# A change to a kernel

A Trainium2 kernel in Tile. Each change is traced through the code before it is run; then its result is given, and at the end why.

## The inputs

From the reference program:

~~~python
D_MODEL = 1024
BATCH = 1
SEQ = 1024
DEPTH = 1
N_META = 16
CHUNK = 64
PAD_FRONT = CHUNK - N_META
N_BRANCH = 3
BRANCH_WIDTH = D_MODEL
NORM_EPS = 1e-6
DT_MIN = 0.001
DT_MAX = 0.1
SSD_HEAD_DIM = 64
SSD_HEADS = BRANCH_WIDTH // SSD_HEAD_DIM
SSD_WIDTH = SSD_HEADS * SSD_HEAD_DIM
SSD_GROUPS = 2
SSD_STATE = 128
SSD_CONV = 4
SSD_XBC = SSD_WIDTH + 2 * SSD_GROUPS * SSD_STATE
SC_WIDTH = BRANCH_WIDTH
SC_CONV = 3
DN_HEAD_DIM = 128
DN_HEADS = BRANCH_WIDTH // DN_HEAD_DIM
DN_WIDTH = DN_HEADS * DN_HEAD_DIM
DN_CONV = 4
IN_SIZES = (
    SSD_WIDTH,
    SSD_XBC,
    SSD_HEADS,
    SC_WIDTH,
    SC_WIDTH,
    SC_WIDTH,
    SC_WIDTH,
    3 * DN_WIDTH,
    DN_WIDTH,
    DN_HEADS,
    DN_HEADS,
    N_BRANCH * D_MODEL,
)
IN_WIDTH = sum(IN_SIZES)
kernel_name = "hybrid_ssd_shortconv_gdn_block"
_first_inputs = setup_inputs
_narrow_inputs = setup_inputs
~~~

The reference program's inputs, by name, type and shape:

~~~text
x: float32 [1, 1024, 1024]
meta_tokens: float32 [16, 1024]
norm_pre: float32 [1, 1024]
norm_post: float32 [1, 1024]
w_in: float32 [1, 1024, 13856]
ssd_conv_w: float32 [1, 4, 1536]
ssd_conv_b: float32 [1, 1536]
ssd_dt_bias: float32 [1, 16]
ssd_a_log: float32 [1, 16]
ssd_d: float32 [1, 16]
ssd_norm: float32 [1, 1024]
sc_conv_w: float32 [1, 3, 1024]
dn_conv_w: float32 [1, 4, 3072]
dn_dt_bias: float32 [1, 8]
dn_a_log: float32 [1, 8]
dn_norm: float32 [1, 128]
w_branch: float32 [1, 3, 1024, 1024]
w_out: float32 [1, 1024, 1024]
~~~

## The kernel

This version passes the check below. Parts that the changes do not touch are left out, as marked.

~~~python
from contextlib import ExitStack
import concourse.bass as bass
import concourse.tile as tile
from concourse import mybir
from concourse.masks import make_identity
from concourse._compat import with_exitstack
F32 = mybir.dt.float32
F32R = mybir.dt.float32r
F16 = mybir.dt.float16
AF = mybir.ActivationFunctionType
ALU = mybir.AluOpType
PSUM = bass.MemoryType.PSUM
DRAM = bass.MemoryType.DRAM
P = 128
D = 1024
KT = D // P
SEQ = 1024
META = 16
TK = META + SEQ
HALO = 4
XO, XW = 48, 1088
HALF = 512
EPS = 1e-6
NCH = 1 + SEQ // P
C_SZ, C_SX, C_SB, C_SC, C_DT = 0, 1024, 2048, 2304, 2560
C_CB, C_CC, C_CH, C_CG = 2576, 3600, 4624, 5648
C_Q, C_K, C_V, C_DZ = 6672, 7696, 8720, 9744
C_DB, C_DA, C_G = 10768, 10776, 10784
SSD_H, DN_H = 16, 8
NDEC = SSD_H + DN_H
NSM = NDEC + DN_H
LEVELS = 7
PS_DENSE, PS_MIX = 3, 4
ORDER = (2, 1, 0)
HK = KT // 2
GAPS = {"sm": 1.0, 8: 2.3, 7: 2.0, 6: 1.75, 5: 1.45, "s0": 2.0, "sd": 2.4, "sx": 2.0, "sg": 2.0, "sl": 2.6}
class Block:
    def __init__(self, i, l, n, t0, c0):
        self.i, self.l, self.n, self.t0, self.c0 = i, l, n, t0, c0
        self.w = l * n
        self.toks = slice(t0, t0 + l * n)
        self.outs = slice(t0 - META, t0 - META + l * n)
        self.chunks = slice(c0, c0 + n)
        self.levels = l.bit_length() - 1
    def tok(self, j):
        return slice(self.t0 + j * self.l, self.t0 + (j + 1) * self.l)
    def out(self, j):
        return slice(self.t0 - META + j * self.l, self.t0 - META + (j + 1) * self.l)
    def col(self, j):
        return slice(j * self.l, (j + 1) * self.l)
    def split(self, ap):
        return ap.rearrange("p (c f) -> p c f", c=self.n)
# ... lines 53 to 55 left out
BLOCKS = (B0, B1, B2)
BIG = (B1, B2)
def three(t0):
    n = TK - t0
    b = n // 6 * 2
    return [(t0, n - 2 * b), (t0 + n - 2 * b, b), (t0 + n - b, b)]
TWO = [(META, HALF), (META + HALF, HALF)]
# ... lines 63 to 68 left out
):
    nc = tc.nc
    V, A, GP, PE, DMA = nc.vector, nc.scalar, nc.gpsimd, nc.tensor, nc.sync
    w_in, w_branch, w_out = w_in[0], w_branch[0], w_out[0]
    x, out = x[0], out[0]
    def hand_pool(name, bufs=1, **kw):
        st = ExitStack()
        return st.enter_context(tc.tile_pool(name=name, bufs=bufs, reuse_waits="tile", **kw)), st
    pers = ctx.enter_context(tc.tile_pool(name="pers", bufs=1))
# ... lines 78 to 81 left out
    dram = ctx.enter_context(tc.tile_pool(name="dram", bufs=1, space=DRAM))
    def mt(name):
        return psm.tile([P, 512], F32, tag="m", name=name)
    y_sd = [dram.tile([P, SEQ], F32, name=f"y_sd{i}") for i in range(KT)]
    cum_d = dram.tile([NDEC, TK], F32, name="cum_d")
    OPS = ("11", "n21", "t2", "t3", "t1", "t4", "22")
    opd = {s: {o: dram.tile([P, HK, HALF], F32, name=f"{s}_{o}") for o in OPS}
           for s in ("x", "dn", "sc", "sd", "wo")}
    conv = {(i, j): dram.tile([P, HK, HALF], F32, name=f"conv{i}{j}") for i in range(2) for j in range(2)}
    def quarters(s, i, j):
        return [opd[s][n] for n in {(0, 0): ("11",), (0, 1): ("t1", "t3"), (1, 0): ("n21",), (1, 1): ("22",)}[i, j]]
    def background(eng, *args, **kw):
        tc.keep_in_program_order(eng.dma_start(*args, **kw))
    def sums(s, straight=None):
        o = dict(opd[s], **(straight or {}))
        for dst, a, b in (("t1", None, "11"), ("t3", None, "22"), ("t2", "t1", "22"), ("t4", "t2", "n21")):
            if a:
                background(GP, o[dst], o[a])
                yield 0
            background(GP, o[dst], o[b], accum_op=ALU.add, max_dma_last_dim=2048)
            yield 0
    rin_d = [dram.tile([1, SEQ], F32, name=f"rin_d{g}") for g in range(2)]
    ident = pers.tile([P, P], F32, name="ident")
    make_identity(nc, ident)
    eps = pers.tile([P, 1], F32, name="eps")
    V.memset(eps, EPS)
    warm = pers.tile([P, 1], F32, name="warm")
    A.activation(warm, eps, AF.Sqrt)
    snw = pers.tile([P, KT], F32, name="snw")
    nsnw = pers.tile([P, KT], F32, name="nsnw")
    xh, xl = (xp.tile([P, KT, XW], F32R, name=n, align_bytes=256)[:, :, XO:XO + TK] for n in ("xh", "xl"))
    jobs, raws, splits = [], {}, {}
    def load_raw(i):
        if i < len(jobs) and i not in raws:
            raw = wp.tile([P, KT, P], F32, tag="wraw", name=f"raw{i}")
            DMA.dma_start(raw, jobs[i][0].rearrange("(k p) f -> p k f", p=P))
            raws[i] = raw
    def split(i):
        if i < len(jobs) and i not in splits:
            load_raw(i)
            w = wp.tile([P, 2, KT, P], F32R, tag="w", name=f"w{i}")
            wh, wl = w[:, 0], w[:, 1]
            A.copy(wh, raws[i])
            V.tensor_tensor(wl, raws[i], wh.bitcast(F32), ALU.subtract)
            splits[i] = (wh, wl)
    def run_jobs(i0, i1):
        for i in range(i0, i1):
            split(i)
            load_raw(i + 1)
            w = splits.pop(i)
            for n, cost in enumerate(jobs[i][1](w)):
                if n == 10:
                    split(i + 1)
                    load_raw(i + 2)
                yield cost
    def dense(w, rh, rl, groups, use, m=P, name="d"):
        wh, wl = w
        for gi, (c0, n) in enumerate(groups):
            ps = psd.tile([P, 512], F32, tag="d", name=f"{name}{gi}")
# ... lines 141 to 149 left out
            yield 3 * n
    def weave(mix, n_dense, gap):
        i0 = weave.done
        weave.done = i0 + n_dense
# ... lines 154 to 163 left out
        for _ in stream:
# ... lines 165 to 168 left out
    gain = pool.tile([P, D], F32, name="gain", tag="sca", bufs=1)
    ntile = (TK + P - 1) // P
    def norm_load(i):
        n = min(P, TK - i * P)
        xt = pool.tile([P, D], F32, name=f"xt{i}", tag="tm", bufs=3)
        if i == 0:
            DMA.dma_start(xt[META:], x[0:P - META, :])
            DMA.dma_start(xt[:META], meta)
            GP.dma_start(gain, norm_pre.broadcast_to([P, D]))
        else:
            DMA.dma_start(xt[:n], x[i * P - META:i * P - META + n, :])
        return xt, n
    def norm_tile(i, xt, n):
        sq = pool.tile([P, D], F32, name=f"sq{i}", tag="zT", bufs=2)
        rs = pool.tile([P, 1], F32, name=f"rs{i}", tag="rs", bufs=3)
# ... lines 184 to 199 left out
    identh = cst.tile([P, P], F16, name="identh")
    tri = cst.tile([P, P], F32, name="tri")
    masks = cst.tile([P, LEVELS, P], F16, name="masks")
    cols = cst.tile([P, 256], F32, name="cols")
    dcol = cst.tile([P, KT], F32, name="dcol")
    cmean = cst.tile([P, P], F32, name="cmean")
    cmeanr = cst.tile([P, P], F32R, name="cmeanr")
    eps2 = cst.tile([P, 1], F32, name="eps2")
    ndnw = cst.tile([P, 1], F32, name="ndnw")
    def constants():
# ... lines 210 to 213 left out
        GP.affine_select(out=tri, in_=tri, pattern=[[1, P]], compare_op=ALU.is_ge, fill=0.0, base=0,
                         channel_multiplier=-1)
        V.tensor_copy(identh, ident)
        for n in range(LEVELS):
            m = 1 << n
            nb = P // (2 * m)
            mk0 = pool.tile([P, P], F32, tag="R", name=f"mk{n}", bufs=2)
# ... lines 221 to 230 left out
        rows0 = pool.tile([P, P], F32, tag="vn", name="rows0", bufs=2)
        rows1 = pool.tile([P, P], F32, tag="vn", name="rows1", bufs=2)
# ... lines 233 to 250 left out
    def dn_cw(k, t):
        c = k * 24 + t
        return cols[:, c:c + 1]
    def sc_cw(k, t):
        c = 96 + k * 8 + t
        return cols[:, c:c + 1]
    def sd_cw(k, t):
        c = 128 + k * 12 + t
        return cols[:, c:c + 1]
    def sd_cb(t):
        return cols[:, 176 + t:177 + t]
    dnw = cols[:, 196:197]
    dt_tm = cst.tile([P, NCH, SSD_H], F32, name="dt_tm")
    beta = cst.tile([P, NCH, DN_H], F32, name="beta")
    nbeta = cst.tile([P, NCH, DN_H], F32, name="nbeta")
    ncum = cst.tile([P, NCH, NDEC], F32, name="ncum")
    necum = cst.tile([P, NCH, NDEC], F32, name="necum")
    edec = cst.tile([P, NCH, NDEC], F32, name="edec")
    etot = cst.tile([P, NCH, NDEC], F32, name="etot")
    sm_parts = {}
    def scalars_load():
        wraw = pool.tile([P, KT, NSM], F32, name="smw", tag="AH128", bufs=2)
        for c0, o0, n in ((C_DT, 0, SSD_H), (C_DA, SSD_H, DN_H), (C_DB, NDEC, DN_H)):
            DMA.dma_start(wraw[:, :, o0:o0 + n], w_in[:, c0:c0 + n].rearrange("(k p) f -> p k f", p=P))
        bias = pool.tile([P, NSM], F32, name="smbias", tag="S", bufs=2)
# ... lines 276 to 278 left out
        alog = pool.tile([P, NDEC], F32, name="alog", tag="S", bufs=2)
        DMA.dma_start(alog[:, 0:SSD_H], ssd_a_log.broadcast_to([P, SSD_H]))
        DMA.dma_start(alog[:, SSD_H:NDEC], dn_a_log.broadcast_to([P, DN_H]))
        swa = pool.tile([P, KT, 2, NSM], F32R, name="swa", tag="XU128", bufs=2)
        swb = pool.tile([P, KT, 2, NSM], F32R, name="swb", tag="XU128", bufs=2)
# ... lines 284 to 287 left out
        sp = pool.tile([2 * NSM, TK], F32, name="sproj", tag="vT", bufs=1)
        add2 = pool.tile([2 * NSM, NSM], F32, name="add2", tag="vn", bufs=2)
        V.tensor_tensor(add2, ident[:2 * NSM, 0:NSM], ident[:2 * NSM, NSM:2 * NSM], ALU.add)
        sm_parts.update(bias=bias, alog=alog, sp=sp, add2=add2)
        def products():
            for gi, (c0, n) in enumerate(three(0)):
                o = psd.tile([P, 512], F32, tag="d", name=f"sm{gi}")[:2 * NSM, :n]
                for k in range(KT):
                    PE.matmul(o, lhsT=swa[:, k].rearrange("p a f -> p (a f)"), rhs=xh[:, k, c0:c0 + n],
                              start=k == 0, stop=False)
                    PE.matmul(o, lhsT=swb[:, k].rearrange("p a f -> p (a f)"), rhs=xl[:, k, c0:c0 + n],
                              start=False, stop=k == KT - 1)
                    if k < KT - 1:
                        yield 2 * n
                A.copy(sp[:, c0:c0 + n], o)
                yield 2 * n
        return products()
    def scalars():
        bias, alog, sp, add2 = (sm_parts[n] for n in ("bias", "alog", "sp", "add2"))
        def t(name, tag, dt=F32):
            return pool.tile([P, NCH, NDEC], dt, name=name, tag=tag + "128", bufs=2)
        ps = mt("smt")
# ... lines 310 to 313 left out
        v = pool.tile([P, NCH, NSM], F32, name="smv", tag="F128", bufs=2)
# ... lines 315 to 322 left out
        ea = pool.tile([P, NDEC], F32, name="smea", tag="vn", bufs=2)
        A.activation(e, vd, AF.Abs)
        A.activation(e, e, AF.Exp, scale=-1.0)
# ... lines 326 to 365 left out
    def big(name, tag, bufs, n=TK):
        return pool.tile([P, n], F32, name=name, tag=tag, bufs=bufs)
    def tmp(name, n=TK + HALO):
        return pool.tile([P, n], F32, name=name, tag="t", bufs=5)
    def tmaj(name):
        return pool.tile([P, NCH, P], F32, name=name, tag="tm", bufs=3)
    def sq_mat(b, name, tag, bufs, dt=F32):
        return pool.tile([b.l, b.n, b.l], dt, name=f"{name}_{b.i}", tag=f"{tag}{b.l}", bufs=bufs)
    def conv_job(cw, dst, t0, name, bias=None):
        def go(w):
            raw = tmp(name + "raw")
# ... lines 377 to 391 left out
        return go
    def act_job(dst, name, fn=AF.Silu):
        def go(w):
            yield from dense(w, xh, xl, TWO,
                             lambda o, c0, n: A.activation(dst[:, c0 - META:c0 - META + n], o, fn), name=name)
        return go
    def lazy(col, fn):
        jobs.append((w_in[:, col:col + P], fn))
    def cum_row(hd, name):
        r = tmp(name)
        DMA.dma_start(r[:, :TK], cum_d[hd:hd + 1, :].broadcast_to([P, TK]))
        return r
    def decay(row, hd, b, name):
        f = sq_mat(b, name, "F", 2)
        V.tensor_tensor(f, b.split(row[:b.l, b.toks]), ncum[:b.l, b.chunks, hd:hd + 1].broadcast_to([b.l, b.n, b.l]),
                        ALU.add)
        GP.affine_select(out=f, in_=f, pattern=[[0, b.n], [1, b.l]], compare_op=ALU.is_ge, fill=-30000.0, base=0,
                         channel_multiplier=-1)
        A.activation(f, f, AF.Exp)
        return f
    def to_tm(src, b, name, t0=0):
        ps = mt(f"{name}{b.i}")
        for j in range(b.n):
            tk = b.tok(j)
            PE.transpose(ps[:b.l, j * P:(j + 1) * P], src[:, tk.start - t0:tk.stop - t0], ident)
        return ps[:b.l, :b.n * P].rearrange("p (c f) -> p c f", f=P)
    def dn_jobs(h, tiles):
        n = f"dn{h}"
        def k(w):
            kq = tiles["kq"] = pool.tile([P, 2, TK], F32, name=n + "kq", tag="kq", bufs=2)
            tiles["k"], tiles["q"] = kq[:, 0, :], kq[:, 1, META:]
            yield from conv_job(lambda i: dn_cw(i, 8 + h), tiles["k"], 0, n + "k")(w)
        def q(w):
            yield from conv_job(lambda i: dn_cw(i, h), tiles["q"], META, n + "q")(w)
        def z(w):
            tiles["z"] = big(n + "z", "zT", 2, SEQ)
            yield from act_job(tiles["z"], n + "z")(w)
        def v(w):
            tiles["v"] = big(n + "v", "vT", 1)
            yield from conv_job(lambda i: dn_cw(i, 16 + h), tiles["v"], 0, n + "v")(w)
        lazy(C_K + h * P, k)
        lazy(C_Q + h * P, q)
        lazy(C_DZ + h * P, z)
        lazy(C_V + h * P, v)
    def dn_mix(h, tiles):
        qT, kT, vT, zT = (tiles[c] for c in "qkvz")
# ... lines 438 to 443 left out
        rn = pool.tile([P, NCH], F32, name=n + "rn", tag="rn", bufs=2)
# ... lines 445 to 453 left out
        A.activation(rn, rn, AF.Sqrt, bias=eps)
# ... lines 455 to 471 left out
        PT, Y, AH, AL, XU = {}, {}, {}, {}, {}
        def idb(b):
            return identh[:b.l, None, :b.l].broadcast_to([b.l, b.n, b.l])
        for b in BLOCKS:
# ... lines 476 to 499 left out
            XU[b] = pool.tile([b.l, 2 * b.w + b.l], F16, name=f"{n}XU{b.i}", tag=f"XU{b.l}", bufs=2)
            yield 1500
        def U(b):
            return b.split(XU[b][:, 0:b.w])
        def X(b):
            return b.split(XU[b][:, b.w:2 * b.w])
        def parity(ap, m, odd):
            return ap.rearrange("p (q h i) -> p q h i", h=2, i=m)[:, :, odd, :]
        def both(b, m):
            pair = XU[b][:, 0:2 * (b.w + m)].rearrange("p (u r) -> p u r", u=2)[:, :, 0:b.w]
            return pair.rearrange("p u (q h i) -> p u q h i", h=2, i=m)[:, :, :, 0, :]
        def masked(b, lv):
            c = sq_mat(b, f"{n}C{lv}", "C", 4, F16)
            V.tensor_tensor(c, AH[b], masks[:b.l, lv:lv + 1, :b.l].broadcast_to([b.l, b.n, b.l]), ALU.mult)
            return c
        C = {b: masked(b, 0) for b in BLOCKS}
# ... lines 516 to 523 left out
        for lv in range(1, LEVELS):
            m = 1 << lv
            todo = [b for b in BLOCKS if lv < b.levels]
            Z = {}
            bank = None
            for b in todo:
# ... lines 530 to 533 left out
                for j in range(b.n):
                    PE.matmul(pz[:, j * b.l // 2:(j + 1) * b.l // 2], lhsT=C[b][:, j, :],
                              rhs=parity(U(b)[:, j, :], m, 0), start=True, stop=True)
                z = Z[b] = sq_mat(b, f"{n}Z{lv}", "Z", 2, F16)
                zf = z.rearrange("p c l -> p (c l)")
                GP.memset(parity(zf, m, 1), 0.0)
                A.copy(parity(zf, m, 0), pz.rearrange("p (q i) -> p q i", i=m))
                if lv + 1 < b.levels:
                    C[b] = masked(b, lv + 1)
            yield 2000
            for b in todo:
                hw = b.w // 2
                pux = mt(f"{n}u{lv}_{b.i}")
                for u in range(2):
                    for j in range(b.n):
                        o = pux[:b.l, u * hw + j * b.l // 2:u * hw + (j + 1) * b.l // 2]
                        lhs, rhs = (X(b), Z[b]) if u == 0 else (Z[b], X(b))
                        PE.matmul(o, lhsT=lhs[:, j, :], rhs=parity(rhs[:, j, :], m, u), start=True, stop=True)
                xu = both(b, m)
                V.tensor_tensor(xu, pux[:b.l, :b.w].rearrange("p (u q i) -> p u q i", u=2, i=m), xu, ALU.add)
            yield 2200
        E = {}
        for b in BLOCKS:
            pr = mt(f"{n}e{b.i}")
            for j in range(b.n):
                PE.matmul(pr[:b.l, b.col(j)], lhsT=AH[b][:, j, :], rhs=U(b)[:, j, :], start=True, stop=False)
                PE.matmul(pr[:b.l, b.col(j)], lhsT=AL[b][:, j, :], rhs=U(b)[:, j, :], start=False, stop=True)
            iu = sq_mat(b, n + "iu", "C", 4, F16)
            V.tensor_tensor(iu, idb(b), U(b), ALU.subtract)
            E[b] = sq_mat(b, n + "E", "Z", 2, F16)
            V.tensor_tensor(E[b], b.split(pr[:b.l, :b.w]), iu, ALU.add)
        yield 2000
        for b in BLOCKS:
            py = mt(f"{n}y{b.i}")
            for j in range(b.n):
                PE.matmul(py[:b.l, b.col(j)], lhsT=E[b][:, j, :], rhs=X(b)[:, j, :], start=True, stop=True)
            Y[b] = sq_mat(b, n + "Y", "Y", 2)
            V.tensor_tensor(Y[b], b.split(py[:b.l, :b.w]), X(b), ALU.add)
        yield 2000
        A.activation(ec, ec, AF.Exp)
        V.tensor_tensor(ec, qT[:, :SEQ], ec, ALU.mult)
        A.activation(qT[:, :SEQ], qT[:, :SEQ], AF.Square, scale=P * EPS ** 0.5)
        S = None
        tail = []
        for b in BLOCKS:
            po = None if b is B0 else psm.tile([P, 512], F32, tag="o", name=f"{n}o{b.i}", bufs=1)
            for j in range(b.n):
                c = b.c0 + j
                if S is None:
                    R = vtm[:b.l, c, :]
                else:
                    pks = mt(f"{n}ks{c}")
                    PE.matmul(pks[:b.l, :P], lhsT=kT[:, b.tok(j)], rhs=S, start=True, stop=True)
                    R = pool.tile([P, P], F32, name=f"{n}R{c}", tag="R", bufs=2)
                    V.scalar_tensor_tensor(R, pks[:, :P], necum[:, c, hd:hd + 1], vtm[:, c, :], ALU.mult, ALU.add)
                    yield 1000
                pvn = mt(f"{n}pn{c}")
                PE.matmul(pvn[:b.l, :P], lhsT=Y[b][:, j, :], rhs=R, start=True, stop=True)
                vn = pool.tile([P, P], F32, name=f"{n}vn{c}", tag="vn", bufs=2)
                A.mul(vn[:b.l], pvn[:b.l, :P], beta[:b.l, c, h:h + 1])
                yield 1000
                Sn = None
                if c < NCH - 1:
                    psu = mt(f"{n}su{c}")
                    PE.matmul(psu[:, :P], lhsT=kd[:b.l, c, :], rhs=vn[:b.l], start=True, stop=True)
                    Sn = pool.tile([P, P], F32, name=f"{n}S{c}", tag="S", bufs=2)
                    if S is None:
# ... lines 601 to 603 left out
                if b is not B0:
                    oo = po[:, j * P:(j + 1) * P]
                    PE.matmul(oo, lhsT=S, rhs=ec[:, b.out(j)], start=True, stop=False)
                    PE.matmul(oo, lhsT=vn, rhs=PT[b][:, j, :], start=False, stop=True)
                S = Sn
                yield 1000
            if b is B0:
                continue
            osq = pool.tile([P, HALF], F32, name=f"{n}osq{b.i}", tag="An128", bufs=2)
            A.activation(osq, po, AF.Square)
            GP.tensor_tensor(osq, osq, qT[:, b.outs], ALU.add)
            oh = pool.tile([P, HALF], F32R, name=f"{n}oh{b.i}", tag="PT128", bufs=2)
            A.copy(oh, osq)
            ol = pool.tile([P, HALF], F32R, name=f"{n}ol{b.i}", tag="ol", bufs=2)
            GP.tensor_tensor(ol, osq, oh.bitcast(F32), ALU.subtract)
            V.scalar_tensor_tensor(zT[:, b.outs], po, dnw if h // HK == b.i - 1 else ndnw, zT[:, b.outs],
                                   ALU.mult, ALU.mult)
            tail.append((b, osq, oh, ol))
        yield 4500
        for b, osq, oh, ol in tail:
            pm = mt(f"{n}ms{b.i}")
            PE.matmul(pm, lhsT=cmeanr, rhs=oh, start=True, stop=False)
            PE.matmul(pm, lhsT=cmeanr, rhs=ol, start=False, stop=True)
            A.activation(osq, pm, AF.Sqrt, bias=eps2)
            V.reciprocal(osq, osq)
            V.tensor_tensor(zT[:, b.outs], zT[:, b.outs], osq, ALU.mult)
            yield 1500
        for j in range(2):
            for dst in quarters("dn", h // HK, j):
                DMA.dma_start(dst[:, h % HK, :], zT[:, j * HALF:(j + 1) * HALF])
    def sc_jobs(t):
        n = f"sc{t}"
        tl = {}
        h0 = META - 2
        def c(w):
            tl["c"] = tmp(n + "c")
            yield from dense(w, xh, xl, three(h0), lambda o, c0, m: A.copy(tl["c"][:, c0:c0 + m], o), name=n + "c")
        def hh(w):
            ch = tl["c"]
            yield from dense(w, xh, xl, three(h0),
                             lambda o, c0, m: V.tensor_tensor(ch[:, c0:c0 + m], o, ch[:, c0:c0 + m], ALU.mult),
                             name=n + "h")
            acc = tl["a"] = big(n + "a", "sca", 1, SEQ)
            V.tensor_scalar(acc, ch[:, h0:h0 + SEQ], sc_cw(0, t), None, ALU.mult)
            for k in range(1, 3):
                V.scalar_tensor_tensor(acc, ch[:, h0 + k:h0 + k + SEQ], sc_cw(k, t), acc, ALU.mult, ALU.add)
        def g(w):
            gs = tmp(n + "g")
            yield from act_job(gs, n + "g")(w)
            V.tensor_tensor(tl["a"], tl["a"], gs[:, :SEQ], ALU.mult)
            for j in range(2):
                (GP if t == KT - 1 else DMA).dma_start(conv[t // HK, j][:, t % HK, :], tl["a"][:, j * HALF:(j + 1) * HALF])
        return (C_CC + t * P, c), (C_CH + t * P, hh), (C_CG + t * P, g)
    pairs = {}
    def pair(i):
        if i not in pairs:
            pairs[i] = pool.tile([P, 2, TK], F32, name=f"pair{i}", tag="kq", bufs=2)
        return pairs[i]
    def sdg_jobs(g, grp):
        n = f"sg{g}"
        def bj(w):
            grp["B"] = big(n + "B", "vT", 1)
            yield from conv_job(lambda i: sd_cw(i, 8 + g), grp["B"], 0, n + "B", sd_cb(8 + g))(w)
        def cj(w):
            grp["C"] = pair(g)[:, 0, :]
            yield from conv_job(lambda i: sd_cw(i, 10 + g), grp["C"], META, n + "C", sd_cb(10 + g))(w)
        lazy(C_SB + g * P, bj)
        lazy(C_SC + g * P, cj)
    def sd_jobs(t, tiles):
        n = f"sd{t}"
        def xj(w):
            tiles["x"] = pair(t % 2)[:, 1, :]
            yield from conv_job(lambda i: sd_cw(i, t), tiles["x"], 0, n + "x", sd_cb(t))(w)
        def zj(w):
            tiles["z"] = big(n + "z", "zT", 2, SEQ)
            tiles["r"] = [cum_row(2 * t + a, f"{n}r{a}") for a in range(2)]
            yield from act_job(tiles["z"], n + "z")(w)
        lazy(C_SX + t * P, xj)
        lazy(C_SZ + t * P, zj)
    def sdg_mix(g, grp):
        n = f"sg{g}"
        BT, CT = grp["B"], grp["C"]
        Btm = grp["Btm"] = tmaj(n + "Btm")
        cb = grp["cb"] = {}
        for b in BLOCKS:
            pb = to_tm(BT, b, n + "pb")
            A.copy(Btm[:b.l, b.chunks, :], pb)
            yield 1000
            if b is B0:
                continue
            pc = mt(f"{n}cb{b.i}")
            for j in range(b.n):
                PE.matmul(pc[:, b.col(j)], lhsT=BT[:, b.tok(j)], rhs=CT[:, b.out(j)], start=True, stop=True)
            cb[b] = sq_mat(b, n + "cb", "An", 2)
            A.copy(cb[b], b.split(pc))
            yield 750
    def sd_mix(t, grp, tiles):
# ... lines 701 to 704 left out
        if t % 4 == 0:
            grp["sqa"] = {b: pool.tile([P, b.w], F32, name=f"sqa{t}_{b.i}", tag="Y128", bufs=2) for b in BIG}
        sqa = grp["sqa"]
        rows = tiles["r"]
        ec = rows[0][:, META:TK]
        xd, xw = tmaj(n + "xd"), tmaj(n + "xw")
        def per_head(src, b):
            return src[:b.l, b.chunks, h0:h0 + 2].unsqueeze(3).broadcast_to([b.l, b.n, 2, 64])
        def heads(ap):
            return ap.rearrange("p c (a b) -> p c a b", a=2)
        H = {b: pool.tile([P, b.n, P], F32, name=f"{n}H{b.i}", tag="XU128", bufs=2) for b in BIG}
        for b in BLOCKS:
# ... lines 717 to 720 left out
            yield 800 if b is B0 else 1600
            psu = mt(f"{n}su{b.i}")
            for j in range(b.n):
                c = b.c0 + j
                if c == NCH - 1:
                    continue
                PE.matmul(psu[:, j * P:(j + 1) * P], lhsT=Btm[:b.l, c, :], rhs=xw[:b.l, c, :], start=True, stop=True)
            for j in range(b.n):
                c = b.c0 + j
                if c == NCH - 1:
                    continue
# ... lines 732 to 734 left out
                else:
                    for a in range(2):
                        sl = slice(a * 64, (a + 1) * 64)
                        V.scalar_tensor_tensor(Hn[:, sl], H[b][:, j, sl], etot[:, c, h0 + a:h0 + a + 1],
                                               psu[:, j * P + a * 64:j * P + (a + 1) * 64], ALU.mult, ALU.add)
            if b is not B0:
                G = []
                for a in range(2):
                    f = decay(rows[a], h0 + a, b, f"{n}F{a}")
                    A.activation(ec[a * 64:(a + 1) * 64, b.outs], rows[a][a * 64:(a + 1) * 64, b.toks], AF.Exp)
                    V.tensor_tensor(f, f, cb[b], ALU.mult)
                    G.append(f)
                    yield 2600
                po = psm.tile([P, 512], F32, tag="o", name=f"{n}o{b.i}", bufs=1)
                for j in range(b.n):
                    PE.matmul(po[:, b.col(j)], lhsT=H[b][:, j, :], rhs=CT[:, b.out(j)], start=True, stop=True)
            if b is B0:
                continue
            pdg = mt(f"{n}dg{b.i}")
            for j in range(b.n):
                for a in range(2):
                    sl = slice(a * 64, (a + 1) * 64)
                    PE.matmul(pdg[sl, b.col(j)], lhsT=xd[:, b.c0 + j, sl], rhs=G[a][:, j, :], start=True, stop=True)
            V.tensor_tensor(ec[:, b.outs], po, ec[:, b.outs], ALU.mult)
            V.scalar_tensor_tensor(xT[:, b.toks], xT[:, b.toks], dcol[:, t:t + 1], pdg, ALU.mult, ALU.add)
            V.tensor_tensor(xT[:, b.toks], xT[:, b.toks], ec[:, b.outs], ALU.add)
            V.tensor_tensor(zT[:, b.outs], xT[:, b.toks], zT[:, b.outs], ALU.mult)
            yield 600
        A.dma_start(y_sd[t], zT)
        for b in BIG:
            if t % 4 == 0:
                A.activation(sqa[b], zT[:, b.outs], AF.Square)
            else:
                sq = pool.tile([P, b.w], F32, name=f"{n}sq{b.i}", tag="PT128", bufs=2)
                A.activation(sq, zT[:, b.outs], AF.Square)
                V.tensor_tensor(sqa[b], sqa[b], sq, ALU.add)
        if t % 4 == 3:
            yield 3000
            for b in BIG:
                ps = mt(f"{n}ms{b.i}")
                sh = pool.tile([P, b.w], F32R, name=f"{n}sh{b.i}", tag="PT128", bufs=2)
                A.copy(sh, sqa[b])
                sl = pool.tile([P, b.w], F32R, name=f"{n}sl{b.i}", tag="ol", bufs=2)
                V.tensor_tensor(sl, sqa[b], sh.bitcast(F32), ALU.subtract)
                PE.matmul(ps, lhsT=cmeanr, rhs=sh, start=True, stop=False)
                PE.matmul(ps, lhsT=cmeanr, rhs=sl, start=False, stop=True)
                A.activation(sqa[b], ps, AF.Sqrt, bias=eps, scale=P / 512)
                V.reciprocal(sqa[b][0:1, :], sqa[b][0:1, :])
                A.dma_start(rin_d[t // 4][:, b.outs], sqa[b][0:1, :])
    def right_x():
        for i in range(2):
            for j in range(2):
                ts = slice(META + j * HALF, META + (j + 1) * HALF)
                for u in range(2):
                    ks = slice(i * HK + 2 * u, i * HK + 2 * u + 2)
                    t = tmp(f"xr{i}{j}{u}")[:, :SEQ].rearrange("p (k t) -> p k t", k=2)
                    h, l = xh[:, ks, ts].bitcast(F32), xl[:, ks, ts].bitcast(F32)
                    if i == j:
                        V.tensor_tensor(t, h, l, ALU.add)
                    else:
                        V.scalar_tensor_tensor(t, h, -1.0, l, ALU.mult, ALU.subtract)
                    for dst in quarters("x", i, j):
                        background(A, dst[:, 2 * u:2 * u + 2, :], t)
                    yield 0
    def turns(*gens):
        gens = list(gens)
        while gens:
            for g in list(gens):
                if next(g, None) is None:
                    gens.remove(g)
                else:
                    yield 0
    wo_straight = {n: w_out[i * HALF:(i + 1) * HALF, i * HALF:(i + 1) * HALF].rearrange("(k p) f -> p k f", p=P)
                   for i, n in enumerate(("11", "22"))}
    def right_wo():
        for i in range(2):
            for u in range(2):
                rows = w_out[(i * HK + 2 * u) * P:(i * HK + 2 * u + 2) * P, (1 - i) * HALF:(2 - i) * HALF]
                t = tmp(f"won{i}{u}")[:, :SEQ].rearrange("p (k t) -> p k t", k=2)
                background(DMA, t, rows.rearrange("(k p) f -> p k f", p=P))
                yield 0
                A.mul(t, t, -1.0)
                for dst in quarters("wo", i, 1 - i):
                    background(A, dst[:, 2 * u:2 * u + 2, :], t)
                yield 0
    dnt = [{} for _ in range(DN_H)]
    sdt = [{} for _ in range(KT)]
    grps = [{}, {}]
    plan = []
    def slot(kind, mix, *fns):
        n0 = len(jobs)
        for f in fns:
            f()
        plan.append((kind, mix, len(jobs) - n0))
    def chain(*gens):
        for g in gens:
            yield from g()
    sc = iter([f for t in range(KT) for f in sc_jobs(t)])
    def sc_next(n):
        for _ in range(n):
            lazy(*next(sc))
    def beside(main, side, every):
        for n, want in enumerate(main()):
            yield want
            if n % every == every - 1:
                next(side, None)
    pause = lambda n: (0 for _ in range(n))
    early = (lambda: (yield from chain(right_x, lambda: turns(sums("x"), right_wo()),
                                       lambda: turns(sums("wo", wo_straight), pause(6)))))()
    late = sums("dn")
    slot("dn", None, lambda: dn_jobs(0, dnt[0]))
    for h, n in enumerate((3, 3, 2, 3, 2, 3, 2, 3)):
        fs = [lambda h=h: dn_jobs(h + 1, dnt[h + 1])] if h < DN_H - 1 else [
            lambda: sdg_jobs(0, grps[0]), lambda: sd_jobs(0, sdt[0])]
        slot(4 + n, lambda h=h: beside(lambda: dn_mix(h, dnt[h]), early, 9), *fs, lambda n=n: sc_next(n))
    for t in range(KT):
        g = t // 4
        gens = ([lambda g=g: sdg_mix(g, grps[g])] if t % 4 == 0 else []) + [
            lambda t=t, g=g: sd_mix(t, grps[g], sdt[t])]
        mix = lambda gens=gens: beside(lambda: chain(*gens), late, 9)
        fs = []
        if t == 3:
            fs.append(lambda: sdg_jobs(1, grps[1]))
        fs.append((lambda t=t: sd_jobs(t + 1, sdt[t + 1])) if t < KT - 1 else lambda: sc_next(3))
        kind = {0: "s0", 3: "sx", 4: "sg", KT - 1: "sl"}.get(t, "sd")
        slot(kind, mix, *fs)
    tiles0 = [norm_load(i) for i in range(3)]
    smd = scalars_load()
    load_raw(0)
    first = run_jobs(0, 1)
    def take(gen, n):
        for _ in range(n):
            next(gen, None)
# ... lines 868 to 876 left out
    for _ in first:
        pass
    weave.done = 1
    plan[0] = ("sm", scalars(), plan[0][2] - 1)
    for kind, mix, n in plan:
        weave(mix() if callable(mix) else mix, n, GAPS[kind])
    wk_st.close()
    cst_st.close()
# ... lines 885 to 887 left out
    c1 = ctx.enter_context(tc.tile_pool(name="c1", bufs=1, reuse_waits="tile"))
    psc = ctx.enter_context(tc.tile_pool(name="psc", bufs=2, space=PSUM, reuse_waits="tile"))
    c2 = []
    PAIRS = 4
    SUB, ADD = ALU.subtract, ALU.add
    def block(tag):
        return c1.tile([P, HK, HALF], F32, name=tag + "_", tag=tag)
    spare = {}
    def ring(tag, shape, dt, bufs=4):
        spare[tag] = [c1.tile(list(shape), dt, name=f"{tag}_{n}", tag=tag, bufs=bufs) for n in range(bufs)]
    def take_tile(tag, shape, dt, name, bufs=4):
        return spare[tag].pop(0) if spare.get(tag) else c1.tile(list(shape), dt, name=name, tag=tag, bufs=bufs)
    def bank(tag):
        return psc.tile([P, 2, HALF], F32, tag=tag, name="p" + tag)
    def cols_of(src, c0=0):
        def load(t, i, j):
            DMA.dma_start(t, src[i * HALF:(i + 1) * HALF, c0 + j * HALF:c0 + (j + 1) * HALF].rearrange(
                "(k p) f -> p k f", p=P))
        return load
    groups = []
    merged, gate = {}, {}
    class Group:
        def __init__(self, kind, b):
            self.n, self.kind, self.b = len(groups), kind, b
            self.blk, self.raw, self.t, self.w, self.ps, self.st = {}, {}, {}, {}, {}, {}
            self.wsrc = {"g": cols_of(w_in, C_G + b * D), "b": cols_of(w_branch[b]), "cg": cols_of(w_in, C_CG),
                         "cb": cols_of(w_in, C_CB)}.get(kind)
            self.ops = opd[("sd", "sc", "dn")[b] if kind == "b" else "x"]
            if kind == "o":
                self.ops = dict(opd["wo"], **wo_straight)
        def load(self, *tags):
            for tag in tags:
                i, j = int(tag[1]) - 1, int(tag[2]) - 1
                if self.kind == "o":
                    self.blk[tag] = merged[j, i]
                else:
                    if self.n or tag not in self.blk:
                        self.blk[tag] = block(tag)
                    self.wsrc(self.blk[tag], j, i)
    POST = ("cb",)
# ... lines 928 to 935 left out
    def wk(t, u):
        return t[:, :, u * 256:(u + 1) * 256]
    NEG = (1, 4, 5)
    BANK = "yzyyzyz"
    LEFT = ("a11", "a12", "s2", "a21", "a11", "a22", "a12")
    def from_stream(g, ph):
        return g.n == 0 and ph < 2
    def t_load(g, ph):
        if from_stream(g, ph):
            return
        for u in range(2):
            t = g.raw[ph, u] = take_tile("tr", (P, 2, HALF), F32, f"tr{g.n}_{ph}{u}")
            DMA.dma_start(t, g.ops[OPS[ph]][:, 2 * u:2 * u + 2, :])
    def t_prep(g, ph, u):
        if from_stream(g, ph):
            ks, ts = slice(ph * HK + 2 * u, ph * HK + 2 * u + 2), slice(META, META + HALF)
            g.t[ph, u] = xh[:, ks, ts], xl[:, ks, ts]
            return
        h = take_tile("th", (P, 2, HALF), F32R, f"th{g.n}_{ph}{u}")
        l = c1.tile([P, 2, HALF], F32R, name=f"tl{g.n}_{ph}{u}", tag="tl", bufs=4)
        src = g.raw.pop((ph, u))
        A.copy(h, src)
        V.tensor_tensor(l, src, h.bitcast(F32), SUB)
        g.t[ph, u] = h, l
    def w_prep(g, ph, u):
        k = g.blk
        if ph == 2:
            if u == 0 and g.n:
                k["s2"] = block("s2")
            V.tensor_tensor(wk(k["s2"], u), wk(k["a22"], u), wk(k["a21"], u), SUB)
        src = wk(k[LEFT[ph]], u)
        w = c1.tile([P, 2, HK, 256], F32R, name=f"w{g.n}_{ph}{u}", tag="w", bufs=3)
        if ph in NEG and not from_stream(g, ph):
            A.mul(w[:, 0], src, -1.0)
            V.scalar_tensor_tensor(w[:, 1], src, -1.0, w[:, 0].bitcast(F32), ALU.mult, SUB)
        else:
            A.copy(w[:, 0], src)
            V.tensor_tensor(w[:, 1], src, w[:, 0].bitcast(F32), SUB)
        g.w[ph, u] = w
    def left_sum(g, dst, x, y, op):
        k = g.blk
        for u in range(2):
            V.tensor_tensor(wk(k[dst], u), wk(k[x], u), wk(k[y], u), op)
    def product(g, ph, q):
        u = q // 2
        fresh = ph in (0, 4) or (g.n, ph) == (0, 1)
        if fresh and q % 2 == 0:
            g.ps[BANK[ph], u] = bank(BANK[ph])
        o = g.ps[BANK[ph], u][:, q % 2, :]
        w = g.w[ph, u]
        cs = slice((q % 2) * P, (q % 2 + 1) * P)
        for k in range(HK):
            th, tl = g.t[ph, k // 2]
            r1, r2 = th[:, k % 2, :], tl[:, k % 2, :]
            PE.matmul(o, lhsT=w[:, 0, k, cs], rhs=r1, start=fresh and k == 0, stop=False, skip_group_check=not fresh)
            PE.matmul(o, lhsT=w[:, 0, k, cs], rhs=r2, start=False, stop=False, skip_group_check=not fresh)
            PE.matmul(o, lhsT=w[:, 1, k, cs], rhs=r1, start=False, stop=k == HK - 1, skip_group_check=not fresh)
    def passing(g, ph, u):
        if ph == 0 and g.n:
            g.ps["z", u] = bank("z")
            A.copy(g.ps["z", u], g.ps["y", u])
        elif ph in (0, 2, 3):
            t = g.st[ph, u] = c1.tile([P, 2, HALF], F32, tag=f"u{ph or 3}", name=f"u{ph}_{g.n}{u}", bufs=2)
            A.copy(t, g.ps["y", u])
    def quarter_tile(store, name, i, j):
        if (i, j) not in store:
            store[i, j] = c2[0].tile([P, HK, HALF], F32, name=f"{name}{i}{j}", tag=f"{name}{i}{j}")
        return store[i, j]
    def finish(g, i, j, u):
        t = g.ps["y" if (i, j) == (1, 0) else "z", u]
        part = {(0, 0): None if g.n else 0, (1, 1): 3, (0, 1): 2}.get((i, j))
        if part is not None:
            k = g.st.pop((part, u))
            V.tensor_tensor(k, t, k, ADD)
            t = k
        qs = slice(2 * u, 2 * u + 2)
        if g.kind == "g":
            if u == 0:
# ... lines 1014 to 1019 left out
        elif g.kind == "cb":
            cv = gate[i, j][:, qs, :]
            V.scalar_tensor_tensor(cv, t, 1.0 if i == j else -1.0, cv, ALU.mult, ALU.mult)
            for dst in quarters("sc", i, j):
                GP.dma_start(dst[:, qs, :], cv)
        elif g.kind == "b":
            gt, m = gate[i, j][:, qs, :], quarter_tile(merged, "mg", i, j)[:, qs, :]
# ... lines 1027 to 1038 left out
    def out_setup():
        fin["gpost"] = c1.tile([P, D], F32, name="gpost", tag="gpost", bufs=2)
        DMA.dma_start(fin["gpost"], norm_post.broadcast_to([P, D]))
        fin["ss"] = c1.tile([P, SEQ // P, 4], F32, name="oss", tag="oss")
        fin["junk"] = c1.tile([P, HALF], F32, name="ojunk", tag="rin")
    def residual(tag, t0):
        xr = block(tag).rearrange("p k f -> p (k f)")
        for v in range(2):
            t = t0 + v
            fin["x", t] = xr[:, v * D:(v + 1) * D]
            DMA.dma_start(fin["x", t], x[t * P:(t + 1) * P, :])
    def out_piece(i, j, q, src, dst):
        t = i * PAIRS + q
        ss = fin["ss"][:, t, :]
        A.activation(fin["junk"], src, AF.Square, accum_out=ss[:, j:j + 1])
        V.tensor_tensor(dst, src, fin["gpost"][:, j * HALF:(j + 1) * HALF], ALU.mult)
        fin["o", t, j] = dst
        if ("o", t, 1 - j) not in fin:
            return
        tot = ss[:, 2:3]
        V.tensor_tensor(tot, ss[:, 0:1], ss[:, 1:2], ADD)
        A.activation(tot, tot, AF.Sqrt, bias=eps, scale=1.0 / D)
        V.reciprocal(tot, tot)
        for jj in (1 - j, j):
            es = slice(jj * HALF, (jj + 1) * HALF)
            o = fin["o", t, jj]
            V.scalar_tensor_tensor(o, o, tot, fin["x", t][:, es], ALU.mult, ADD)
            (DMA if jj else A).dma_start(out[t * P:(t + 1) * P, es], o)
    def scale_tasks():
        todo = []
        def close():
            i, j, u, t, r = todo.pop(0)
            n = i * HK + 2 * u
            for k in range(2):
                w = (snw if i == j else nsnw)[:, n + k:n + k + 1]
                V.scalar_tensor_tensor(t[:, k, :], t[:, k, :], w, r, ALU.mult, ALU.mult)
            for dst in quarters("sd", i, j):
                background(GP, dst[:, 2 * u:2 * u + 2, :], t)
        for i in range(2):
            for j in range(2):
                js = slice(j * HALF, (j + 1) * HALF)
                for u in range(2):
                    if todo:
                        close()
                    if u == 0:
                        r = take_tile("rin", (P, HALF), F32, f"rin{i}{j}", 1)
                        DMA.dma_start(r, rin_d[i][:, js].broadcast_to([P, HALF]))
                    t = c1.tile([P, 2, HALF], F32, name=f"ys{i}{j}{u}", tag="gpost", bufs=2)
                    for k in range(2):
                        background(GP, t[:, k, :], y_sd[i * HK + 2 * u + k][:, js])
                    todo.append((i, j, u, t, r))
                    yield 0
                    yield 0
        close()
    scale, sd_sums, sc_sums = scale_tasks(), sums("sd"), sums("sc")
    tick = c1.tile([P, 1], F32, name="tick", tag="tick")
    sc0 = 7 * (2 + len(POST))
    def extra(n, q):
        if q == 2 and 8 <= n < 25:
            next(scale, None)
        side = sc_sums if n in range(sc0 + 1, sc0 + 7) else sd_sums if n in range(sc0 + 8, sc0 + 20, 2) else None
        if q == 3 and side is not None:
            h = groups[n // 7].t[n % 7, 0][0]
            tc.keep_in_program_order(GP.tensor_copy(tick, h[:, 0, 0:1].bitcast(F32)))
            next(side, None)
    PARKED = {0: (0, 0), 3: (1, 1), 4: (1, 0), 5: (0, 1)}
    g0 = groups[0]
    with tc.high_priority(offset=400):
        g0.load("a11")
    for tag in ("a22", "a12", "a21"):
        g0.blk[tag] = block(tag)
    ring("tr", (P, 2, HALF), F32)
    ring("rin", (P, HALF), F32, 1)
    g0.blk["s2"] = block("s2")
    ring("th", (P, 2, HALF), F32R)
    with tc.high_priority(offset=400):
        for u in range(2):
            t_prep(g0, 0, u)
            w_prep(g0, 0, u)
    g0.load("a12", "a22", "a21")
    steps = [(g, ph) for g in groups for ph in range(7)]
    for n, (g, ph) in enumerate(steps):
        nxt = groups[g.n + 1] if g.n < last else None
        prev = groups[g.n - 1] if g.n else None
        if n + 2 < len(steps):
            t_load(*steps[n + 2])
        if nxt is not None:
            nxt.load(*{3: ("a21",), 4: ("a11",), 5: ("a22",), 6: ("a12",)}.get(ph, ()))
        if (g.n, ph) == (0, 2):
            xp_st.close()
            c2.append(ctx.enter_context(tc.tile_pool(name="c2", bufs=1, side="right", reuse_waits="tile")))
        if g.kind == POST[0] and ph in PARKED:
            ij = PARKED[ph]
            gate.pop(ij, None)
# ... lines 1133 to 1141 left out
        for q in range(PAIRS):
# ... lines 1143 to 1148 left out
            if q == 1:
                if ph == 3:
                    left_sum(g, "a11", "a11", "s2", ADD)
                elif ph == 4:
                    left_sum(g, "a12", "a12", "s2", SUB)
                elif ph == 6 and nxt is not None and nxt.kind != "o":
                    left_sum(nxt, "a21", "a11", "a21", SUB)
            if q % 2:
                if ph == 0 and prev is not None:
                    finish(prev, 0, 1, u)
                elif ph == 2:
# ... lines 1160 to 1170 left out
_INS = ["x", "meta_tokens", "norm_pre", "norm_post", "w_in", "ssd_conv_w", "ssd_conv_b", "ssd_dt_bias", "ssd_a_log",
        "ssd_d", "ssd_norm", "sc_conv_w", "dn_conv_w", "dn_dt_bias", "dn_a_log", "dn_norm", "w_branch", "w_out"]
_OUTS = [((1, 1024, 1024), "float32")]
def kernel(**inputs):
# ... lines 1175 to 1178 left out
    from concourse.bass_utils import run_bass_kernel_spmd as _run
    nc = _bacc.Bacc("TRN2", target_bir_lowering=False, num_devices=1)
    arrays, args = {}, []
    for name in _INS:
        a = _np.ascontiguousarray(inputs[name])
        arrays[f"in_{name}_dram"] = a
        args.append(nc.dram_tensor(f"in_{name}_dram", a.shape, _mybir.dt.from_np(a.dtype), kind="ExternalInput").ap())
    for i, (shape, dtype) in enumerate(_OUTS):
        dt = _mybir.dt.from_np(_np.dtype(dtype))
        args.append(nc.dram_tensor(f"out_{i}_dram", shape, dt, kind="ExternalOutput").ap())
    with _tile.TileContext(nc) as tc:
        hybrid_block(tc, *args)
    r = _run(nc, [arrays], core_ids=[0])
# ... lines 1192 to 1194 left out
~~~

## The check

Each version is built for the chip and then run in the instruction-level simulator with its race detector on. The run must end, and the outputs must be finite and agree with the reference within bounds. A version can fail by a data race, a semaphore race, a deadlock, NaN or inf, wrong values, a read of memory that it has not written, or a refusal by the build. The simulator fills memory that was never written with NaN and refuses most reads of bytes that still belong to an earlier tile. Tile gives a tile its slot at its first write; tiles of one tag take their slots in the order in which the code first writes them, while other ready work may be reordered; a deadlock over slots is found when the kernel is built. The race detector takes semaphore waits and drains, with what follows from them, as order. Queue order serves between TensorE's matmuls and transposes, except in the row-tile case below; on another engine it does not order a compute instruction's write after an earlier compute instruction's read, whatever the distance. It also counts as data races, when nothing orders them, two engines on one PSUM bank and 32-partition quadrant, reads included; two matmuls from different row tiles of one tiling mode into one bank and quadrant; and two Pool instructions in which different Q7 cores both read or both write the same 16 partitions, the cores being counted from each operand's start partition. A wait on an engine's compute instruction covers its earlier compute instructions. Most reads of SBUF or PSUM bytes last written under another tensor's name are refused, padding included.

## Change 1, to the kernel above

~~~diff
--- before.py
+++ after.py
@@ -770,17 +770,16 @@
                 V.tensor_tensor(sqa[b], sqa[b], sq, ALU.add)
         if t % 4 == 3:
             yield 3000
+            ps = mt(f"{n}ms")
             for b in BIG:
-                ps = mt(f"{n}ms{b.i}")
-                sh = pool.tile([P, b.w], F32R, name=f"{n}sh{b.i}", tag="PT128", bufs=2)
-                A.copy(sh, sqa[b])
-                sl = pool.tile([P, b.w], F32R, name=f"{n}sl{b.i}", tag="ol", bufs=2)
-                V.tensor_tensor(sl, sqa[b], sh.bitcast(F32), ALU.subtract)
-                PE.matmul(ps, lhsT=cmeanr, rhs=sh, start=True, stop=False)
-                PE.matmul(ps, lhsT=cmeanr, rhs=sl, start=False, stop=True)
-                A.activation(sqa[b], ps, AF.Sqrt, bias=eps, scale=P / 512)
-                V.reciprocal(sqa[b][0:1, :], sqa[b][0:1, :])
-                A.dma_start(rin_d[t // 4][:, b.outs], sqa[b][0:1, :])
+                for j in range(b.n):
+                    c = b.c0 - 1 + j
+                    PE.matmul(ps[:, 2 * c:2 * c + 2], lhsT=sqa[b][:, b.col(j)], rhs=cmean[:, 0:2], start=True, stop=True)
+            r = pool.tile([P, SEQ // P], F32, name=f"{n}r", tag="rn", bufs=2)
+            A.activation(r, ps[:, :2 * SEQ // P].rearrange("p (c a) -> p c a", a=2)[:, :, 0], AF.Sqrt, bias=eps, scale=P / 512)
+            V.reciprocal(r, r)
+            with nc.allow_non_contiguous_dma(reason="a factor a token"):
+                A.dma_start(rin_d[t // 4].rearrange("o (c p) -> p (o c)", p=P), r)
     def right_x():
         for i in range(2):
             for j in range(2):
@@ -817,6 +816,23 @@
                 for dst in quarters("wo", i, 1 - i):
                     background(A, dst[:, 2 * u:2 * u + 2, :], t)
                 yield 0
+    def scale_first():
+        for j in range(2):
+            js = slice(j * HALF, (j + 1) * HALF)
+            r = pool.tile([P, HALF], F32, name=f"rin0{j}", tag="vT", bufs=1)
+            background(GP, r, rin_d[0][:, js].broadcast_to([P, HALF]))
+            for u in range(2):
+                t = tmp(f"ys0{j}{u}")[:, :SEQ].rearrange("p (k t) -> p k t", k=2)
+                for k in range(2):
+                    background(GP, t[:, k, :], y_sd[2 * u + k][:, js])
+                yield 0
+                yield 0
+                for k in range(2):
+                    w = (snw if j == 0 else nsnw)[:, 2 * u + k:2 * u + k + 1]
+                    V.scalar_tensor_tensor(t[:, k, :], t[:, k, :], w, r, ALU.mult, ALU.mult)
+                for dst in quarters("sd", 0, j):
+                    background(GP, dst[:, 2 * u:2 * u + 2, :], t)
+                yield 0
     dnt = [{} for _ in range(DN_H)]
     sdt = [{} for _ in range(KT)]
     grps = [{}, {}]
@@ -841,7 +857,7 @@
     pause = lambda n: (0 for _ in range(n))
     early = (lambda: (yield from chain(right_x, lambda: turns(sums("x"), right_wo()),
                                        lambda: turns(sums("wo", wo_straight), pause(6)))))()
-    late = sums("dn")
+    late, later = sums("dn"), scale_first()
     slot("dn", None, lambda: dn_jobs(0, dnt[0]))
     for h, n in enumerate((3, 3, 2, 3, 2, 3, 2, 3)):
         fs = [lambda h=h: dn_jobs(h + 1, dnt[h + 1])] if h < DN_H - 1 else [
@@ -851,7 +867,7 @@
         g = t // 4
         gens = ([lambda g=g: sdg_mix(g, grps[g])] if t % 4 == 0 else []) + [
             lambda t=t, g=g: sd_mix(t, grps[g], sdt[t])]
-        mix = lambda gens=gens: beside(lambda: chain(*gens), late, 9)
+        mix = lambda gens=gens, t=t: beside(lambda: chain(*gens), late if t < 4 else later, 4 if t < 4 else 3)
         fs = []
         if t == 3:
             fs.append(lambda: sdg_jobs(1, grps[1]))
@@ -951,7 +967,7 @@
             ks, ts = slice(ph * HK + 2 * u, ph * HK + 2 * u + 2), slice(META, META + HALF)
             g.t[ph, u] = xh[:, ks, ts], xl[:, ks, ts]
             return
-        h = take_tile("th", (P, 2, HALF), F32R, f"th{g.n}_{ph}{u}")
+        h = c1.tile([P, 2, HALF], F32R, name=f"th{g.n}_{ph}{u}", tag="th", bufs=4)
         l = c1.tile([P, 2, HALF], F32R, name=f"tl{g.n}_{ph}{u}", tag="tl", bufs=4)
         src = g.raw.pop((ph, u))
         A.copy(h, src)
@@ -964,7 +980,7 @@
                 k["s2"] = block("s2")
             V.tensor_tensor(wk(k["s2"], u), wk(k["a22"], u), wk(k["a21"], u), SUB)
         src = wk(k[LEFT[ph]], u)
-        w = c1.tile([P, 2, HK, 256], F32R, name=f"w{g.n}_{ph}{u}", tag="w", bufs=3)
+        w = take_tile("w", (P, 2, HK, 256), F32R, f"w{g.n}_{ph}{u}", 3)
         if ph in NEG and not from_stream(g, ph):
             A.mul(w[:, 0], src, -1.0)
             V.scalar_tensor_tensor(w[:, 1], src, -1.0, w[:, 0].bitcast(F32), ALU.mult, SUB)
@@ -1074,7 +1090,7 @@
                 V.scalar_tensor_tensor(t[:, k, :], t[:, k, :], w, r, ALU.mult, ALU.mult)
             for dst in quarters("sd", i, j):
                 background(GP, dst[:, 2 * u:2 * u + 2, :], t)
-        for i in range(2):
+        for i in (1,):
             for j in range(2):
                 js = slice(j * HALF, (j + 1) * HALF)
                 for u in range(2):
@@ -1094,7 +1110,7 @@
     tick = c1.tile([P, 1], F32, name="tick", tag="tick")
     sc0 = 7 * (2 + len(POST))
     def extra(n, q):
-        if q == 2 and 8 <= n < 25:
+        if q == 2 and 9 <= n < 18:
             next(scale, None)
         side = sc_sums if n in range(sc0 + 1, sc0 + 7) else sd_sums if n in range(sc0 + 8, sc0 + 20, 2) else None
         if q == 3 and side is not None:
@@ -1109,8 +1125,8 @@
         g0.blk[tag] = block(tag)
     ring("tr", (P, 2, HALF), F32)
     ring("rin", (P, HALF), F32, 1)
+    ring("w", (P, 2, HK, 256), F32R, 3)
     g0.blk["s2"] = block("s2")
-    ring("th", (P, 2, HALF), F32R)
     with tc.high_priority(offset=400):
         for u in range(2):
             t_prep(g0, 0, u)
~~~

### Trace

1. The diff, in order.
- `sd_mix` tail: one PSUM tile `ps` (tag "m") for both blocks. Eight fp32 matmuls use `sqa` slices as `lhsT` and `cmean[:, 0:2]` as `rhs`. There is a new `r` [P, 8] (tag "rn"), and a strided DMA goes to `rin_d`. The `sh`/`sl` tiles go.
- `scale_first`: `r` in tag "vT" (bufs 1), `t` in tag "t" (bufs 5), GP background DMAs, and writes to the "sd" quarters with i = 0.
- `late, later`: a second side generator.
- `mix`: side chosen by `t`, every 4 or 3 yields.
- `t_prep`: "th" no longer comes from a ring. `w_prep`: "w" comes from one.
- `scale_tasks`: i = 1 only. `extra`: n from 9 to 17.
- Setup: ring "w" added, ring "th" removed.

2. Indices of the norm matmuls. `c = b.c0 - 1 + j`. B1 follows the one-chunk B0, so c0 = 1 and c = 0..3; B2 has c0 = 5 and c = 4..7. Output columns are 0:2, ..., 14:16, and the read is `ps[:, :16]`, with every second column taken. Each of these columns has been written. Out[token, a] = sum over p of sqa[p, token] * cmean[p, a]. The operands are both F32, K = 128, M = 128, N = 2, and the output is fp32 in one bank, all legal.

3. Do eight `start=True` matmuls in one bank destroy each other? The Trainium skill's page "PSUM — Partial Sum Buffer" says that `first_mm` clears written-bits over the bank and leaves data alone. Each group is one matmul on its own columns, so nothing accumulates after a clear. Closed. ScalarE reads only after all eight, through Tile's dependency on the tile.

4. Value of `cmean`. Its fill is in left-out lines of `constants`. It is an F32 twin of `cmeanr`, which the old code used with the same `scale=P / 512`. The printed lines give no sign that its columns differ. The result is the mean over 512 channels plus eps, then root and reciprocal, as before.

5. `r` and its DMA. Tag "rn" holds [P, 9] fp32 with bufs 2; [P, 8] fits. `rin_d` viewed "o (c p) -> p (o c)" has p step 1 and c step 128, and o has size 1, giving [128, 8], equal to `r`. Token c*128 + p comes from partition p, column c, matching step 2. There are 1024 four-byte runs on 16 engines, 64 each, far below 65,535, and the non-contiguous form is wrapped in its permission. All 1024 entries of the row get written.

6. Does `late` still finish? `sums` yields 1 + 1 + 2 + 2 = 6 times. Printed yields: `sdg_mix` 1 + 2 + 2 = 5; `sd_mix` 3 + 4 + 2 = 9, plus 1 at t = 3. With every = 4: t = 0 has 14, so 3 calls; t = 1 and 2 have 2 each; t = 3 has 10, so 2. That makes 9 calls for 6 needed. All "dn" stores come from mixes before t = 0.

7. Does `later` finish? It has 2 * 2 * 3 = 12 yields, and its last store precedes the twelfth. With every = 3: t = 4 gives 4 (n = 2, 5, 8, 11), t = 5 gives 3, t = 6 gives 3, and t = 7 with 10 yields gives 3. That is 13 calls, one spare. Hidden yields could only add calls. The lambda binds `t=t`, so the choice is correct.

8. Contents of `scale_first`. It first runs at t = 4, after the t = 3 tail has traced the write of `rin_d[0]`; `y_sd[0..3]` are traced earlier too. Weight index 2u + k and the j == 0 sign match the old i = 0 case. Destinations are "11" for j = 0 and "t1", "t3" for j = 1, the same halves. `snw` and `nsnw` are in `pers`; their fill is in left-out lines, so nothing printed places it after this read.

9. Could the "vT" slot deadlock? The first call comes at n = 2 of t = 4: B0 gives n = 0, B1 gives n = 1 and 2. At that point `BT` (group 1's B, tag "vT", bufs 1) still has its B2 reads ahead: `to_tm(BT, b, ...)` and the `pc` matmuls. The write of `r` must wait for them, and it is kept in order on GP. Do those reads need a GP instruction behind it? The transposes need `ident`, `BT` and an "m" bank. Earlier "m" banks are freed by `A.copy` into `Btm` and `cb[B1]`. The `pc` matmuls need `CT`, which was produced in the previous slot. None of that is on GP or needs `r`. PE and ScalarE proceed, `BT` is released, then `r` lands. Dense work can be reordered around them. The wait is long but acyclic, provided the order kept is that of the GP queue. The second `r` follows all traced reads of the first.

10. Tag "t", 5 slots. Within slot t: two current rows, one conv raw and one `ys` make 4. After `zj(t+1)` starts: two current rows, two next rows and one `ys` make 5, the raw being finished in trace order. In the last slot, two rows plus one of sc `c` or `g` plus one `ys` make 4. The next `ys` is first written after the previous one's stores. Five suffices in code order, even with GP kept in order.

11. Are `ys` reads ordered? DMA loads on GP, VectorE scaling and GP stores are all on Tile tiles, so completion waits are emitted. The page "DMA: Bandwidth & Descriptors" gives no order between DMAs of one queue; the waits provide it. `zT` to `y_sd` is on ScalarE's queue and tracked in the DRAM tile.

12. `scale_tasks` with i = 1: 4 rounds of 2 yields make 8, then `close()` needs a ninth call. n = 9..17 is 9 calls. The sd sums begin at sc0 + 8 = 29, later. The i = 0 quarters are complete from step 7.

13. Rings. `ring("w", ..., 3)` makes three tiles of the same shape that `take_tile` asks for, and further ones come fresh with bufs 3. "th" now has bufs 4 directly, first used at phase 2 since phases 0 and 1 stream from `xh`. Tag sizes are unchanged, so the sum does not grow; only the placement moves, under tile-wise waits.

14. Weighing. No fault follows from the printed lines. The riskiest new access is the background write of `r` into "vT" while `BT` is still needed. It is closed by `PE.transpose(...)` and `A.copy(Btm...)`, which need nothing from GP. The residual risks are the one-call margin in step 7 and the left-out fills of `snw` and `cmean`. A pass is forecast, with deadlock next in line.

Verdict before the run: it passes the check (chance of passing: 75 in 100).

### Result

The version passed the check. It also gave the right result on a Trainium2 chip.

## Why change 1 passed

A near version produced NaN or inf:

~~~text
NonfiniteError: sd_t1_106 has 131072 nan elements, 50%
~~~

From that version to this one:

~~~diff
--- before.py
+++ after.py
@@ -868,5 +868,5 @@
         gens = ([lambda g=g: sdg_mix(g, grps[g])] if t % 4 == 0 else []) + [
             lambda t=t, g=g: sd_mix(t, grps[g], sdt[t])]
-        mix = lambda gens=gens, t=t: beside(lambda: chain(*gens), late if t < 5 else later, 6 if t < 5 else 3)
+        mix = lambda gens=gens, t=t: beside(lambda: chain(*gens), late if t < 4 else later, 4 if t < 4 else 3)
         fs = []
         if t == 3:
~~~

The easiest place to break was the number of times `beside` calls `next(side, None)` on `scale_first`. Nothing drains that generator afterwards, and `for i in (1,)` in `scale_tasks` no longer fills the i = 0 quarters.

`scale_first` yields 12 times. Its stores run during calls 3, 6, 9 and 12. The last one (j = 1, u = 1) writes `dst[:, 2:4, :]` of "t1" and "t3".

In the passing version, `late if t < 4 else later` with period 3 starts at t = 4. There `sdg_mix` adds 5 yields to the 9 of `sd_mix`, so the slots t = 4 to 7 give 4 + 3 + 3 + 3 = 13 calls, one more than needed.

The near version used `t < 5`, which left t = 5 to 7 on the printed yields: 3 + 3 + 3 = 9 calls. The store of call 12 was never emitted. The missing half of "t1" is 128 × 2 × 512 = 131072 elements of 262144, exactly the message's 131072 and 50%.

The rule comes from the code (each quarter must be stored in full) and from the check's NaN fill of unwritten memory. "t3" would have lacked the same half, though the message names only `sd_t1_106`. `late` stays covered: 9 calls against 6 yields.

The trace in hindsight. Step 7 decided it: 12 yields against 4 + 3 + 3 + 3 = 13 calls, with the last store before the twelfth yield. Those counts hold on recount, and so do step 6's 9 calls for 6 yields and step 12's 9 calls for 8 yields plus `close()`. 

Step 14 ranked the "vT" slot first and the call margin only as a residual; the near run shows the margin was what broke. The result settles the doubts over the fills of `cmean` and `snw` (steps 4 and 8) and over a deadlock on "vT" or "t" (steps 9 and 10). Those steps, and the yield counts of `sd_mix`, rested partly on left-out lines.

To carry over. When work moves into a side generator advanced every few yields and never drained, count the calls it receives over all its slots against the call that emits its last store, including what a changed starting slot removes.
